# A change to a kernel

A Trainium2 kernel in raw Bass. Each change is traced through the code before it is run; then its result is given, and at the end why.

## The inputs

From the reference program:

~~~python
D_MODEL = 1024
BATCH = 1
SEQ = 128
DEPTH = 2
DEC_BATCH = 1
DEC_SEQ = 512
PAST_LEN = 128
GRID_W = 64
HEAD_DIM = 64
N_HEADS = 8
N_KV_HEADS = 2
GROUP = N_HEADS // N_KV_HEADS
ATTN_W = N_HEADS * HEAD_DIM
KV_W = N_KV_HEADS * HEAD_DIM
WINDOW = 128
BLOCK = 128
HY_W = 512
FILT_EMB = 33
FILT_BANDS = (FILT_EMB - 1) // 2
FILT_HIDDEN = 64
D_FF = 2816
CONV_W = 3
ROPE_BASE = 10000.0
LN_EPS = 1e-5
DEEPNORM_ALPHA = (2 * DEPTH) ** 0.25
DEEPNORM_BETA = (8 * DEPTH) ** -0.25
IN_COLS = ATTN_W + 2 * KV_W + 3 * HY_W + 2 * D_MODEL
SPLITS = [ATTN_W, ATTN_W + KV_W, ATTN_W + 2 * KV_W, ATTN_W + 2 * KV_W + 3 * HY_W,
          ATTN_W + 2 * KV_W + 3 * HY_W + D_MODEL]
kernel_name = 'hybrid_dit_swa_hyena_deepnorm_step'
~~~

The reference program's inputs, by name, type and shape:

~~~text
x_prompt: float32 [1, 128, 1024]
x_sample: float32 [1, 512, 1024]
cache_k: float32 [1, 2, 128, 2, 64]
cache_v: float32 [1, 2, 128, 2, 64]
c: float32 [1, 1024]
c_ctx: float32 [1024]
w_ada: float32 [2, 1024, 6144]
b_ada: float32 [2, 6144]
w_in: float32 [2, 1024, 4352]
attn_sink: float32 [2, 8]
hy_conv_w: float32 [2, 3, 1536]
hy_conv_b: float32 [2, 1536]
filt_w1: float32 [2, 33, 64]
filt_b1: float32 [2, 64]
filt_freq1: float32 [2, 64]
filt_w2: float32 [2, 64, 64]
filt_b2: float32 [2, 64]
filt_freq2: float32 [2, 64]
filt_w3: float32 [2, 64, 1024]
hy_bias: float32 [2, 512]
w_pa: float32 [2, 512, 1024]
w_pb: float32 [2, 512, 1024]
w_out: float32 [2, 1024, 1024]
ln1_g: float32 [2, 1024]
ln1_b: float32 [2, 1024]
w_up: float32 [2, 1024, 5632]
ffn_conv_w: float32 [2, 3, 2816]
ffn_conv_b: float32 [2, 2816]
w_down: float32 [2, 2816, 1024]
ln2_g: float32 [2, 1024]
ln2_b: float32 [2, 1024]
~~~

## The kernel

This version passes the check below. Parts that the changes do not touch are left out, as marked.

~~~python
import math
from contextlib import ExitStack
import numpy as np
import concourse.bass as bass
from concourse import mybir
F32 = mybir.dt.float32
F32R = mybir.dt.float32r
BF16 = mybir.dt.bfloat16
ACT = mybir.ActivationFunctionType
ALU = mybir.AluOpType
P = 128
D_MODEL, DEPTH = 1024, 2
# ... lines 13 to 17 left out
KD = D_MODEL // P
NB = (SEQ + DEC_SEQ) // P
ROW = SEQ + DEC_SEQ + 4
HALF = ROW // 2
# ... lines 22 to 50 left out
def stream():
    order = [(0, "pre", 0), (0, "pre", 1)] + [(0, "ada", s) for s in (6, 4, 7, 5)]
    for layer in range(DEPTH):
# ... lines 54 to 70 left out
assert not _due and DEPTH == 2
PAR = {}
NPAR = 0
for _name, _n in (("b_ada", 48), ("hy_w", 36), ("hy_b", 12), ("hy_bias", 4), ("ln1_g", 8),
                  ("ln1_b", 8), ("ln2_g", 8), ("ln2_b", 8), ("ff_w", 66), ("ff_b", 22),
# ... lines 76 to 88 left out
EVENTS = dict(
# ... lines 90 to 100 left out
    mean_mm=4, mean_sq=4, stat_mm=4, ln_var=4, ln_sqrt=4, ln_rstd=4, ln_mid=4 * KD, ln_norm=4 * KD,
# ... lines 102 to 107 left out
def half(h):
    return slice(HALF * h, HALF * (h + 1))
def groups(h):
    return ((0, C0, C0 + SEQ), (1, L0, HALF)) if h == 0 else ((1, HALF, ROW - 1),)
# ... lines 112 to 123 left out
class Counts:
# ... lines 125 to 134 left out
    def due(self, event, n):
        return self.layer * EVENTS[event] + CREDIT.get(event, 0) + n
# ... lines 137 to 140 left out
    def end(self):
        for e, n in self.n.items():
            assert e == self.order or n == DEPTH * EVENTS[e], (e, n, EVENTS[e])
def _program(nc, A):
    st = ExitStack()
    sem = {n: st.enter_context(nc.semaphore(n)) for n in EVENTS}
    for n in ("raw0", "raw1", "ada_mm", "row_first", "col_mm", "ada_t",
# ... lines 148 to 154 stand in the diff
        return where.enter_context(nc.sbuf_tensor(name, shape, dt))
    x = sb("x", [P, KD, ROW])
    raw = [sb(f"w_raw{i}", [P, CHUNK]) for i in range(2)]
    whi = [sb(f"w_hi{i}", [P, CHUNK], F32R) for i in range(2)]
    wlo = [sb(f"w_lo{i}", [P, CHUNK], F32R) for i in range(2)]
    par = sb("par", [P, -(-NPAR // 16) * 16])
    ident = sb("ident", [P, P])
    rot = sb("rot", [P, P])
    ones = sb("ones", [P, P])
# ... lines 164 to 178 left out
    with ExitStack() as s:
        win = sb("windows", [P, 10, HY_W], F32, s)
        w3 = sb("w3", [P, DEPTH, 2 * HY_W], F32, s)
# ... lines 182 to 236 left out
    with ExitStack() as s:
        sums = sb("sums", [P, 2, ROW], F32, s)
# ... lines 239 to 266 left out
    g_kept = nc.dram_tensor("g_kept", (DEPTH, P, PAIRS, 2, HY_W), F32, kind="Internal").ap()
# ... lines 268 to 270 left out
    ax = st.enter_context(nc.psum_tensor("aux_psum", [P, 4, 512], F32))
    def pair(i):
        return gp[:, 2 * (i % 2):2 * (i % 2) + 2, 0:HALF]
# ... lines 274 to 283 left out
        at = C0 if b == 0 else L0 + P * (b - 1)
        return slice(at, at + P)
    def u_cols(b):
        at = L0 + 2 * P * ((b - 1) // 2) + (b - 1) % 2
# ... lines 288 to 292 left out
    parc = lambda name, i: par[:, PAR[name] + i:PAR[name] + i + 1]
# ... lines 294 to 333 left out
    def early_bank(n, hf):
        where, at = EARLY_BANKS[n]
        return (gp, ax)[where][:, at + hf, 0:HALF]
    def early_pair(n):
        where, at = EARLY_BANKS[n]
        return (gp, ax)[where][:, at:at + 2, 0:HALF]
# ... lines 340 to 349 left out
    mm, tr = nc.tensor.matmul, nc.tensor.transpose
    block = st.enter_context(nc.Block())
    @block.sync
    def _(sp):
        lane = Counts(None)
        due = lane.due
        for dst, src in ((w1, "w1"), (feat, "feat"), (mlpv, "mlpv"), (w2, "w2")):
            sp.dma_start(dst[:, :], A[src]).then_inc(sem["mlp_in"], 16)
        sp.dma_start(cs[:, :, :], A["cond"]).then_inc(sem["cond_in"], 16)
        sp.dma_start(ident[:, :], A["ident"]).then_inc(sem["ident_in"], 16)
        sp.wait_ge(sem["mlp_in"], 16 * 4)
        for n, (L, what, i) in enumerate(STREAM):
            lane.start(L)
            if n in (1, 2):
                for c in ((0,), (1, 2, 3))[n - 1]:
                    sp.dma_start(ada_home[c][:, :], A["ada"][c]).then_inc(sem[f"ada_in{c}"], 16)
            if n >= 2:
                before = STREAM[n - 2]
                if before[1] == "pre":
                    sp.wait_ge(sem["pre_split"], n - 1)
                elif before[1] == "ada" and before[0] == 0 and before[2] < ADA_ROWS:
                    sp.wait_ge(sem["ada_mm"], before[2] + 1)
                elif before[1] == "ada":
                    sp.wait_ge(sem["ada_t"], 4 * (ADA_LATER.index((before[0], before[2])) + 1))
                else:
                    sp.wait_ge(sem["w_split"], NG * before[0] + CREDIT["w_split"] + before[2] + 1)
# ... lines 376 to 379 left out
            elif GEMM[i][0] in "FI":
                src, w = A["".join(map(str, GEMM[i]))], width(i)
            else:
                src, w = A["w_" + GEMM[i][0]][L, GEMM[i][1]], width(i)
                if GEMM[i][0] == "proj" and GEMM[i][1] < EARLY:
                    src = src[:, w:2 * w]
# ... lines 386 to 392 stand in the diff
    def _(pe):
        pe.sem_inc(sem["down_mm"], CREDIT["down_mm"])
        def ada(c):
            gi = c // 2
            if c % 2 == 0 and gi >= 2:
                pe.wait_ge(sem["row_first"], gi - 1)
# ... lines 399 to 405 left out
            for i in range(4):
                kk = 4 * (c % 2) + i
                last = mm(gp[0:2, gi % 2, :], cs[:, kk, :], w[:, 512 * i:512 * (i + 1)],
                          start=kk == 0, stop=kk == KD - 1)
            last.then_inc(sem["ada_mm"], 1)
        def mlp(lay, n):
            a, b = ((0, 512), (512, 1024), (1024, NT))[n]
            i = 3 * lay + n
            if lay:
                pe.wait_ge(sem["mlp_sin"], n + 1)
            mm(mlp_bank(lay, n)[:, 0:b - a], (w1, w2)[lay][:, :], (feat, h1T)[lay][:, a:b], start=True, stop=True)\
                .then_inc(sem["mlp_mm"], 1)
        def filter_rows(l, n0, n1):
            for n in range(n0, n1):
# ... lines 420 to 423 left out
                mm(ax[:, i % 4, :], h2T[:, at:at + P], w3[:, l, HY_W * (n % 2):HY_W * (n % 2 + 1)],
                   start=True, stop=True).then_inc(sem["filt_mm"], 1)
        def g_spectrum(l, pair_):
# ... lines 427 to 429 left out
            for o in range(2):
# ... lines 431 to 435 left out
                for kb, pl in enumerate(places):
                    blk = 4 * (pair_ % 3) + 2 * o + kb
                    cols_ = slice(P * blk, P * (blk + 1))
                    for n, (w, v) in enumerate(((whi, vhi0), (whi, vlo0), (wlo, vhi0))):
                        last = mm(gp[:, 2 + r % 2, :], w[s][:, cols_], v[:, pl, :],
# ... lines 441 to 446 left out
        pe.wait_ge(sem["cond_ready"], 1)
        ada(0)
        pe.wait_ge(sem["mlp_sin"], 6)
# ... lines 450 to 472 left out
        pe.wait_ge(sem["ident_in"], 16)
# ... lines 474 to 479 left out
        due, raised, now, slot_of = lane.due, lane.raised, lane.now, lane.slot_of
        def tile(g, c, blocks, off, moving, event, ready=None):
# ... lines 482 to 486 left out
            for kk in range(blocks):
                if ready:
                    ready(kk)
                for n, (w, lo) in enumerate(((whi[s], False), (whi[s], True), (wlo[s], False))):
                    for hf in range(2):
                        last = mm(gp[:, 2 * (t % 2) + hf, 0:HALF],
                                  w[:, off + P * kk:off + P * (kk + 1)],
                                  moving(kk, lo)[:, hf * HALF:(hf + 1) * HALF],
                                  start=kk == 0 and n == 0, stop=kk == blocks - 1 and n == 2)
            last.then_inc(sem[event], raised(event))
        def tile_half(g, c, blocks, off, moving, event, hf, ready=None):
            t, s = TILES.index((g, c)), slot_of(g)
            for kk in range(blocks):
                if ready:
                    ready(kk)
                for n, (w, lo) in enumerate(((whi[s], False), (whi[s], True), (wlo[s], False))):
                    last = mm(gp[:, 2 * (t % 2) + hf, 0:HALF],
                              w[:, off + P * kk:off + P * (kk + 1)], moving(kk, lo)[:, half(hf)],
                              start=kk == 0 and n == 0, stop=kk == blocks - 1 and n == 2)
            last.then_inc(sem[event], raised(event))
        def tile_both(g, c, blocks, off, moving, event, ready=None):
# ... lines 508 to 512 left out
            for kk in range(blocks):
                if ready:
                    ready(kk)
                for n, (w, lo) in enumerate(((whi[s], False), (whi[s], True), (wlo[s], False))):
                    for hf in range(2):
                        last = mm(gp[:, 2 * (t % 2) + hf, 0:HALF],
                                  w[:, off + P * kk:off + P * (kk + 1)], moving(kk, lo)[:, half(hf)],
# ... lines 520 to 522 left out
        def opening(g0, event, banks, free, base, between):
            for hf in range(2):
                for p_ in range(2):
# ... lines 526 to 533 left out
                    for kk, cs_ in steps:
                        if p_ == 0:
                            pe.wait_ge(sem["h_ready"], due("h_ready", base + KD * hf + kk + 1))
                        for c in cs_:
                            for n, (w, lo) in enumerate(((whi[s], False), (whi[s], True), (wlo[s], False))):
                                last = mm(banks(c, p_, hf), w[:, P * (KD * c + kk):P * (KD * c + kk + 1)],
                                          (hlo if lo else hhi)[:, kk, half(hf)],
# ... lines 541 to 543 left out
                        if hf == 0 and p_ == 0:
                            between(kk)
        def both(g, moving, event, ready, each=False):
            t0, s = TILES.index((g, 0)), slot_of(g)
            steps = [(0, 0), (0, 1)] + [x for kk in range(KD - 2) for x in ((1, kk), (0, kk + 2))] + [(1, KD - 2), (1, KD - 1)]
            for c, kk in steps:
# ... lines 550 to 554 left out
                for n, (w, lo) in enumerate(((whi[s], False), (whi[s], True), (wlo[s], False))):
                    for hf in range(2):
                        last = mm(gp[:, 2 * ((t0 + c) % 2) + hf, 0:HALF],
                                  w[:, P * (KD * c + kk):P * (KD * c + kk + 1)],
                                  moving(kk, lo)[:, hf * HALF:(hf + 1) * HALF],
# ... lines 560 to 562 left out
        def z_half(g, hf):
# ... lines 564 to 567 left out
            for kk in range(KD):
                for n, (w, src) in enumerate(((whi[s], hhi), (whi[s], hlo), (wlo[s], hhi))):
                    last = mm(gp[:, 2 * (t % 2) + hf, 0:HALF], w[:, P * kk:P * (kk + 1)], src[:, kk, half(hf)],
# ... lines 571 to 586 left out
        def qk(b, n0, n1):
            for n in range(n0, n1):
# ... lines 589 to 594 left out
                for kd, f, m in KEYS[b]:
                    rhs = {"own": lambda: k[pr, 0, CTX], "ctx": lambda: kcT[pr, :],
                           "lat": lambda: k[pr, 0, L0 + P * f:L0 + P * (f + m)]}[kd]()
                    last = mm(ax[:, n % 4, at:at + P * m], q[pr, j, tok(b)], rhs, start=True, stop=True)
# ... lines 599 to 605 left out
        def pv(b, n):
# ... lines 607 to 610 left out
            for kb, (kd, i) in enumerate(key_blocks[b]):
                v = cache_v if kd == "ctx" else vtok[:, 0 if kd == "own" else 1 + i, :]
                last = mm(ax[:, 2, HD * n:HD * (n + 1)], p_t(n)[:, P * kb:P * (kb + 1)],
# ... lines 614 to 624 left out
        def attn_projected(n):
            s = slot_of(gA)
            for kk in range(4):
                for i, (w, a) in enumerate(((whi, ath), (whi, atl), (wlo, ath))):
                    for hf in range(2):
                        last = mm(early_bank(n, hf), w[s][:, P * (4 * n + kk):P * (4 * n + kk + 1)], a[:, kk, half(hf)],
                                  start=kk == 0 and i == 0, stop=kk == 3 and i == 2)
            last.then_inc(sem["pa_mm"], raised("pa_mm"))
        def spectrum(pair_, places):
            s = slot_of(gF if pair_ < 3 else gF1)
            nk = len(places)
            for o in range(2):
# ... lines 637 to 639 left out
                for kb, pl in enumerate(places):
                    blk = 4 * (pair_ % 3) + 2 * o + kb
                    cols_ = slice(P * blk, P * (blk + 1))
                    for n, (w, lo) in enumerate(((whi, False), (whi, True), (wlo, False))):
                        last = mm(spec_bank(r), w[s][:, cols_], v_part(pl, lo),
                                  start=kb == 0 and n == 0, stop=kb == nk - 1 and n == 2)
                last.then_inc(sem["usp_mm"], raised("usp_mm"))
        def inverse(pair_, slot, first, final):
# ... lines 648 to 653 left out
            for o in (1, 0):
                pe.wait_ge(sem["y_ready"], due("y_ready", 2 * pair_ + 2 - o))
                for j in (3, 0, 1, 2):
                    if first and o and j == 2:
                        pe.wait_ge(sem["cinv_out"], due("cinv_out", 1))
                    at = 256 * (2 * (pair_ - 1) + o)
                    for n, (y, w) in enumerate(((yhi, whi), (yhi, wlo), (ylo, whi))):
# ... lines 661 to 678 stand in the diff
                if L == 0 and hf == 0:
                    pe.wait_ge(sem["gsp_late"], 5 + p_)
                if hf:
                    pe.wait_ge(sem["qkv_out"], due("qkv_out", 2 * p_ + 2))
                elif L:
                    for m in (KD - 2, KD - 1):
                        pe.wait_ge(sem["down_out"], lane.prev("down_out", down_i(1, m, p_)))
            def q_between(kk):
                if L and kk == 3:
                    ln_stats(1, 1, lane.prev)
            opening(0, "qkv_mm", lambda c, p_, hf: gp[:, 2 * c + p_, 0:HALF], q_free, 0, q_between)
            h_gemm(2, 1, "qkv_mm")
            h_gemm(3, 1, "qkv_mm")
            def rotated(at):
# ... lines 693 to 695 left out
                mm(ax[:, at % 4, :], rot[:, :], src, start=True, stop=True).then_inc(sem["rot_mm"], raised("rot_mm"))
# ... lines 697 to 766 left out
            for j in range(NHY):
                for o in range(2):
                    cols_ = slice(P * (8 + o), P * (9 + o))
                    for n, (y, w) in enumerate(((yhi, whi), (yhi, wlo), (ylo, whi))):
                        last = mm(ax[:, 2, P * j:P * (j + 1)], y[:, 0, o, P * j:P * (j + 1)], w[s][:, cols_],
# ... lines 772 to 798 left out
            for hf in range(2):
                for m in range(4, KD):
# ... lines 801 to 803 left out
                    between = None
                    if hf and m == 4:
                        between = lambda kk: ln_stats(0, 0, due) if kk == 5 else None
                    pe.wait_ge(sem["out_out"], due("out_out", out_i(m - 2, hf)))
                    tile_half(g, m % 2, KD, m % 2 * KD * P, m_mov, "out_mm", hf, between)
# ... lines 809 to 814 left out
            def up_between(kk):
                if kk == 5:
                    ln_stats(0, 1, due)
            for hf in range(2):
                if hf == 0:
                    opening(at_g("up", 0), "up_mm",
                            lambda c, p_, h: ax[:, 2 * p_, 0:HALF] if c and h else gp[:, 2 * c + p_, 0:HALF],
# ... lines 822 to 829 left out
                    tile_both(g, 0, FH, 0, a_mov, "down_mm", a_in if m == 0 else None)
            for hf in range(2):
                for m in range(KD - 2, KD):
                    g = at_g("down", KD + m)
                    if hf == 0:
                        pe.wait_ge(sem["w_split"], due("w_split", g + 1))
# ... lines 836 to 844 stand in the diff
        lane = Counts("act_order")
        due, raised, now, slot_of = lane.due, lane.raised, lane.now, lane.slot_of
        run = nc.scalar.activation
        act.wait_ge(sem["mlp_in"], 16 * 4)
        act.dma_start(w3[:, 0, :], A["w3"][0]).then_inc(sem["w3_in"], 16)
        act.dma_start(win[:, 0:4, :], A["window"][:, 0:4, :]).then_inc(sem["win_first_in"], 16)
        act.dma_start(win[:, 4:10, :], A["window"][:, 4:10, :]).then_inc(sem["win_rest_in"], 16)
        act.dma_start(w3[:, 1, :], A["w3"][1]).then_inc(sem["w3_next_in"], 16)
        for dst, src in ((mask_in, "mask"), (rot, "rot"), (ones, "ones")):
# ... lines 854 to 857 left out
        run(cs[:, :, :], cs[:, :, :], ACT.Silu).then_inc(sem["cond_ready"], 1)
# ... lines 859 to 881 left out
        def sine(i):
            dst = (h1T, h2T)[i // 3]
            a, b = ((0, 512), (512, 1024), (1024, NT))[i % 3]
            act.wait_ge(sem["mlp_arg"], i + 1)
            run(dst[:, a:b], dst[:, a:b], ACT.Sin, scale=WHOLE_TURN).then_inc(sem["mlp_sin"], 1)
# ... lines 887 to 956 left out
        def square(w, m, h=None):
            cols_ = slice(0, ROW) if h is None else half(h)
            ev, n = ("out_out", out_i(m, h or 0)) if w == 0 else ("down_out", down_i(1, m, h or 0))
            act.wait_ge(sem[ev], due(ev, n + (h is None)))
            if m >= 3:
                act.wait_ge(sem["sum2_out"], due("sum2_out", sum_i(w, m - 2, h or 0)))
            dst = sq[:, m % 2, cols_] if m else sums[:, 1, cols_]
            run(dst, x[:, m, cols_], ACT.Square).then_inc(sem["sq_out"], raised("sq_out"))
        def mean_square(w, h):
            act.wait_ge(sem["mean_mm"], due("mean_mm", 2 * w + h + 1))
            run((m2_mid, m2_last)[w][:, half(h)], ax[:, h, 0:HALF], ACT.Square, scale=1 / D_MODEL)\
                .then_inc(sem["mean_sq"], raised("mean_sq"))
        def root_rows(w, h):
            act.wait_ge(sem["ln_var"], due("ln_var", 2 * w + h + 1))
            r = ax[:, 2 + h, 0:HALF]
            run(r, r, ACT.Sqrt).then_inc(sem["ln_sqrt"], raised("ln_sqrt"))
        def h_make(base, h, d, sh, sc_):
# ... lines 974 to 979 left out
            run(hhi[:, d, half(h)], hsrc[:, d % 2, half(h)], ACT.Copy).then_inc(sem["h_hi"], raised("h_hi"))
# ... lines 981 to 994 left out
        def q_half(t, h):
            act.wait_ge(sem["qkv_mm"], due("qkv_mm", 4 * h + t + 1))
            run(q[:, t, half(h)], gp[:, 2 * (t % 2) + t // 2, 0:HALF], ACT.Copy).then_inc(sem["qkv_out"], raised("qkv_out"))
        for L in range(DEPTH):
# ... lines 999 to 1028 left out
            if L == 0:
                act.wait_ge(sem["g_spill"], 16 * PAIRS * DEPTH)
# ... lines 1031 to 1034 left out
            def z_rows(i, c):
# ... lines 1036 to 1045 left out
                run(two(dst), src, ACT.Identity, bias=parc("hy_b", zi),
                    scale=parc("hy_w", 3 * zi + 1)).then_inc(sem["z_acc"], raised("z_acc"))
# ... lines 1048 to 1142 left out
            square(0, 0)
            square(0, 1)
            split(at_g("out", 2))
            square(0, 2)
            square(0, 3)
            split(at_g("out", 3))
            for m in range(4, KD):
                square(0, m, 0)
# ... lines 1151 to 1155 left out
            for d in range(KD):
                act.wait_ge(sem["ln_norm"], due("ln_norm", d + 1))
                h_make(H_FFN, 0, d, SH2, SC2)
                if d in (1, 2, 4, 5):
                    square(0, (4, 5, 6, 7)[(1, 2, 4, 5).index(d)], 1)
# ... lines 1161 to 1163 left out
            for d in range(KD):
                act.wait_ge(sem["ln_norm"], due("ln_norm", KD + d + 1))
# ... lines 1166 to 1176 left out
            for hf in range(2):
# ... lines 1178 to 1186 left out
                for m in range(KD):
# ... lines 1188 to 1190 left out
                    if hf and m < KD - 2:
                        square(1, m)
            square(1, KD - 2, 0)
            square(1, KD - 1, 0)
            if L + 1 < DEPTH:
# ... lines 1196 to 1198 left out
            if L + 1 < DEPTH:
# ... lines 1200 to 1202 left out
                act.wait_ge(sem["mod_next"], L + 1)
                act.wait_ge(sem["pads_h"], due("pads_h", 4))
                for d in range(KD):
                    act.wait_ge(sem["ln_norm"], due("ln_norm", 2 * KD + d + 1))
                    h_make(H_NEXT, 0, d, SH1, SC1)
                    if d == 1:
                        square(1, KD - 2, 1)
                    if d == 5:
                        square(1, KD - 1, 1)
# ... lines 1212 to 1216 left out
                for d in range(KD):
                    act.wait_ge(sem["ln_norm"], due("ln_norm", 3 * KD + d + 1))
                    h_make(H_NEXT, 1, d, SH1, SC1)
                    if d == 2 or d == KD - 1:
                        lane.start(L + 1)
                        for t in ((0, 1) if d == 2 else (2, 3)):
                            q_half(t, 0)
                        lane.start(L)
            else:
                for h in range(2):
# ... lines 1227 to 1238 stand in the diff
        lane = Counts("dve_order")
        due, raised, now, slot_of = lane.due, lane.raised, lane.now, lane.slot_of
        V = nc.vector
        TT, TS, STT = V.tensor_tensor, V.tensor_scalar, V.scalar_tensor_tensor
        for n in ("w_split", "m_ready"):
            dve.sem_inc(sem[n], CREDIT[n])
        n_ord = [0]
        def sine_arg(lay, n):
            a, b = ((0, 512), (512, 1024), (1024, NT))[n]
            dve.wait_ge(sem["mlp_mm"], 3 * lay + n + 1)
            arg, turn = (h1T, h2T)[lay][:, a:b], turns[:, 0:b - a]
            TS(arg, mlp_bank(lay, n)[:, 0:b - a], mlpv[:, 2 * lay:2 * lay + 1], freq[:, lay:lay + 1],
               ALU.add, ALU.mult).then_inc(sem["mlp_order"], 1)
            n_ord[0] += 1
            dve.wait_ge(sem["mlp_order"], n_ord[0])
            TS(turn, arg, MAGIC, -MAGIC, ALU.add, ALU.add).then_inc(sem["mlp_order"], 1)
            n_ord[0] += 1
            dve.wait_ge(sem["mlp_order"], n_ord[0])
            TT(arg, arg, turn, ALU.subtract).then_inc(sem["mlp_arg"], 1)
# ... lines 1258 to 1266 left out
        def modulation(v, sums_, bias):
            STT(mod[:, KD * v:KD * (v + 1), :], sums_.rearrange("p (j g) -> p j g", g=2),
                float(v in (1, 4)), bias.unsqueeze(2).to_broadcast([P, KD, 2]), ALU.add, ALU.add).then_inc(sem["mod_done"], raised("mod_done"))
        def ada_t(to, c):
# ... lines 1271 to 1273 left out
            for t in (2 * c, 2 * c + 1):
                for gr in range(2):
# ... lines 1276 to 1281 left out
                    V.tensor_tensor_reduce(out=ada_out[:, :] if first else
                                           ax[:, 2 * gr:2 * gr + 2, :].rearrange("p a b -> p (a b)"),
                                           in0=raw[n % 2][:, D_MODEL * (t % 2):D_MODEL * (t % 2 + 1)],
                                           in1=crow[:, gr, :], scale=1.0, scalar=0.0, op0=ALU.mult,
                                           op1=ALU.add, accum_out=dst).then_inc(sem["ada_t"], 1)
# ... lines 1287 to 1289 left out
        def first_modulation():
# ... lines 1291 to 1295 left out
            STT(mod[:, KD:KD + split_at, :], gp[:, 0, 2 * KD:4 * ADA_ROWS].rearrange("p (j g) -> p j g", g=2), 1.0,
                pairs(0, split_at), ALU.add, ALU.add).then_inc(sem["mlp_order"], 1)
# ... lines 1298 to 1300 left out
            dve.wait_ge(sem["mlp_order"], n_ord[0])
            STT(late, late, 1.0, pairs(split_at, KD), ALU.add, ALU.add).then_inc(sem["mod_done"], raised("mod_done"))
        def filter_blocks(l):
            for m in range(5):
# ... lines 1305 to 1308 left out
                for n in (2 * m, 2 * m + 1):
                    i = 10 * l + n
                    dve.wait_ge(sem["filt_mm"], i + 1)
                    TT(fprod[:, n % 2, :], ax[:, i % 4, :], win[:, n, :], ALU.mult).then_inc(sem["filt_out"], 1)
# ... lines 1313 to 1321 left out
                TT(ssum[:, max(m - 1, 0), :], fprod[:, 0, :], fprod[:, 1, :], ALU.add)\
# ... lines 1323 to 1331 left out
            for n in range(4):
                a, b, op = ((0, 2, ALU.add), (1, 3, ALU.add), (0, 2, ALU.subtract), (1, 3, ALU.subtract))[n]
# ... lines 1334 to 1343 left out
        for lay in range(2):
            TS(freq[:, lay:lay + 1], mlpv[:, 2 * lay + 1:2 * lay + 2], 1 / (2 * math.pi), None, ALU.mult)\
                .then_inc(sem["mlp_order"], 1)
            n_ord[0] += 1
        dve.wait_ge(sem["mlp_order"], n_ord[0])
# ... lines 1349 to 1355 left out
        V.memset(AG1[:, 0:KD], ALPHA).then_inc(sem["mlp_order"], 1)
        V.memset(AG1[:, KD:2 * KD], 0.0).then_inc(sem["mlp_order"], 1)
# ... lines 1358 to 1378 left out
        def over_norm(v, g, b, event, by):
# ... lines 1380 to 1382 left out
            TT(tmp, sc_, wide(b), ALU.mult).then_inc(sem["dve_order"], raised("dve_order"))
            dve.wait_ge(sem["dve_order"], now("dve_order"))
            TT(sh, sh, tmp, ALU.add).then_inc(sem["dve_order"], raised("dve_order"))
            TT(sc_, sc_, wide(g), ALU.mult).then_inc(sem[event], by)
        def taps(rows, accs, ws, event):
            for tap, a in ((0, 0), (2, 2)):
                for i, (z, acc, w) in enumerate(zip(rows, accs, ws)):
                    if tap and i == 0:
                        dve.wait_ge(sem["dve_order"], now("dve_order"))
                    STT(acc[:, 1:ROW - 1], z[:, a:a + ROW - 2], w(tap), acc[:, 1:ROW - 1],
                           ALU.mult, ALU.add).then_inc(sem[event if tap else "dve_order"], raised(event if tap else "dve_order"))
        def conv(i):
            dve.wait_ge(sem["z_acc"], due("z_acc", 2 * i + 2))
            if i < 4:
                taps([zt[:, c, :] for c in range(2)], [ca[:, c, :] for c in range(2)],
                     [lambda tp, z=z: parc("hy_w", 3 * z + tp) for z in (4 + i, 8 + i)], "z_out")
                dve.wait_ge(sem["z_out"], now("z_out"))
                TT(xu[:, i, :], ca[:, 0, :], ca[:, 1, :], ALU.mult).then_inc(sem["xu_ready"], raised("xu_ready"))
            else:
                z0 = 2 * (i - 4)
                taps([zt[:, c, :] for c in range(2)], [x0c[:, z0 + c, :] for c in range(2)],
                     [lambda tp, z=z: parc("hy_w", 3 * z + tp) for z in (z0, z0 + 1)], "z_out")
        def rope(r):
# ... lines 1406 to 1410 left out
            TT(row, row, trig[:, 0, :], ALU.mult).then_inc(sem["dve_order"], raised("dve_order"))
            TT(tmp, ax[:, at % 4, :], trig[:, 1, :], ALU.mult).then_inc(sem["dve_order"], raised("dve_order"))
            dve.wait_ge(sem["dve_order"], now("dve_order"))
            TT(row, row, tmp, ALU.add).then_inc(sem["rot_out"], raised("rot_out"))
        def scores(b, n0, n1):
            nk = len(key_blocks[b]) * P
            for n in range(n0, n1):
                dve.wait_ge(sem["qk_mm"], due("qk_mm", NH * b + n + 1))
                V.tensor_tensor_reduce(out=sc[:, n, 0:nk], in0=ax[:, n % 4, 0:nk],
                                          in1=mask[:, P * MASK_AT[b]:P * MASK_AT[b] + nk], scale=1.0,
                                          scalar=-3e38, op0=ALU.add, op1=ALU.max,
                                          accum_out=small[:, n:n + 1]).then_inc(sem["qk_out"], raised("qk_out"))
        def soft(b):
# ... lines 1424 to 1430 left out
            STT(small[:, 8:16], small[:, 0:8], HD ** -0.5, sink, ALU.mult, ALU.max).then_inc(sem["dve_order"], raised("dve_order"))
            dve.wait_ge(sem["dve_order"], now("dve_order"))
            TS(small[:, 16:24], small[:, 8:16], -1.0, None, ALU.mult).then_inc(sem["dve_order"], raised("dve_order"))
# ... lines 1434 to 1436 left out
        def tpv(b):
            nk = len(key_blocks[b]) * P
            dve.wait_ge(sem["exp_out"], due("exp_out", NH * (b + 1)))
            TT(small[:, 48:56], small[:, 40:48], small[:, 32:40], ALU.add).then_inc(sem["dve_order"], raised("dve_order"))
# ... lines 1441 to 1452 left out
            TT(osb[:, :].rearrange("p (n d) -> p n d", d=HD),
                  ax[:, 2, :].rearrange("p (n d) -> p n d", d=HD),
                  small[:, 56:64].unsqueeze(2).to_broadcast([P, NH, HD]), ALU.mult).then_inc(sem["osb_out"], raised("osb_out"))
# ... lines 1456 to 1461 left out
        def x0_tap(c, tap):
# ... lines 1463 to 1468 left out
            STT(acc, zt[:, c, tap:tap + ROW - 2], parc("hy_w", 3 * (2 + c) + tap), acc,
                ALU.mult, ALU.add).then_inc(sem[event], raised(event))
        def residual(m, t, gate, event, h):
            parts = groups(h)
            for n, (gr, a, b) in enumerate(parts):
                last = n == len(parts) - 1
                STT(x[:, m, a:b], gp[:, 2 * (t % 2) + h, a - HALF * h:b - HALF * h], mod[:, gate + m, gr:gr + 1],
                    x[:, m, a:b], ALU.mult, ALU.add)\
# ... lines 1477 to 1485 left out
        def sum2(w, m, h=None):
            cols_ = slice(0, ROW) if h is None else half(h)
            dve.wait_ge(sem["sq_out"], due("sq_out", sq_i(w, m, h or 0)))
            if m > 1:
                dve.wait_ge(sem["sum2_out"], now("sum2_out"))
            if m == 1:
                STT(sums[:, 1, cols_], sums[:, 1, cols_], LN_EPS * D_MODEL / P, sq[:, 1, cols_], ALU.add, ALU.add)\
# ... lines 1493 to 1499 stand in the diff
            STT(r, r, 1 / D_MODEL, (m2_mid, m2_last)[w][:, half(h)], ALU.mult, ALU.subtract)\
# ... lines 1501 to 1508 stand in the diff
            V.reciprocal(r, r).then_inc(sem["ln_rstd"], raised("ln_rstd"))
# ... lines 1510 to 1522 stand in the diff
            taps([gz[:, sl, :]], [ga[:, sl, :]], [lambda tp: parc("ff_w", 3 * jj + tp)], "up_taps")
        def up_mul(jj):
            sl = jj % 2
            dve.wait_ge(sem["up_gelu"], due("up_gelu", jj + 1))
            dve.wait_ge(sem["up_mm"], due("up_mm", 2 * jj + 6))
            if jj < 2:
                TT(ga[:, sl, half(0)], ga[:, sl, half(0)], gp[:, 2 + jj, 0:HALF], ALU.mult).then_inc(sem["dve_order"], raised("dve_order"))
                TT(ga[:, sl, half(1)], ga[:, sl, half(1)], ax[:, 2 * jj, 0:HALF], ALU.mult).then_inc(sem["up_out"], raised("up_out"))
            else:
                TT(two(ga[:, sl, :]), two(ga[:, sl, :]), pair(TILES.index((at_g("up", jj), 1))), ALU.mult)\
                    .then_inc(sem["up_out"], raised("up_out"))
            lo(actl[:, jj % FH, :], ga[:, sl, :], acth[:, jj % FH, :], "act_hi", jj + 1, "act_ready")
        for L in range(DEPTH):
            lane.start(L)
            dve.wait_ge(sem["params_in"], due("params_in", 16))
            if L == 0:
                g_rows_late(4, 8)
                dve.wait_ge(sem["mask_done"], 1)
# ... lines 1541 to 1553 left out
            if L == 0:
                dve.wait_ge(sem["g_spill"], 16 * PAIRS * DEPTH)
# ... lines 1556 to 1575 left out
            for n in range(4):
                a, b, op = ((0, 2, ALU.add), (1, 3, ALU.add), (0, 2, ALU.subtract), (1, 3, ALU.subtract))[n]
# ... lines 1578 to 1584 left out
            for p_ in range(3):
# ... lines 1586 to 1589 left out
                TT(prod[:, 0, :], ur, gr, ALU.mult).then_inc(sem["dve_order"], raised("dve_order"))
                if p_:
                    dve.wait_ge(sem["y_ready"], due("y_ready", 2 * p_))
                TT(us[:, 0, :], ur, gi, ALU.mult).then_inc(sem["usp_out"], raised("usp_out"))
                dve.wait_ge(sem["usp_mm"], due("usp_mm", 2 * p_ + 2))
                TT(us[:, 1, :], ui, gr, ALU.mult).then_inc(sem["dve_order"], raised("dve_order"))
                TT(prod[:, 1, :], ui, gi, ALU.mult).then_inc(sem["usp_out"], raised("usp_out"))
# ... lines 1597 to 1599 left out
                TT(us[:, 0, :], us[:, 0, :], us[:, 1, :], ALU.add).then_inc(sem["dve_order" if real else "y_src"], raised("dve_order" if real else "y_src"))
# ... lines 1601 to 1615 left out
            for j in range(NHY):
                STT(xu[:, j, CTX], xu[:, j, CTX], parc("hy_bias", j), ax[:, 2, P * j:P * (j + 1)],
                       ALU.mult, ALU.add).then_inc(sem["cinv_out" if j == 3 else "dve_order"], raised("cinv_out" if j == 3 else "dve_order"))
            for o in range(2):
# ... lines 1620 to 1624 left out
                TT(first, first, spec_bank(8 + o), ALU.add).then_inc(sem["usp_out"], raised("usp_out"))
            dve.wait_ge(sem["usp_out"], now("usp_out"))
            dve.wait_ge(sem["y_ready"], due("y_ready", 6))
            for at in range(2):
# ... lines 1629 to 1633 left out
                for to, a, b in ((prod[:, 0, :], ur, gr), (prod[:, 1, :], ui, gi), (us[:, 0, :], ur, gi), (us[:, 1, :], ui, gr)):
                    TT(to, a, b, ALU.mult).then_inc(sem["dve_order"], raised("dve_order"))
                dve.wait_ge(sem["dve_order"], now("dve_order"))
                TT(ur, prod[:, 0, :], prod[:, 1, :], ALU.subtract).then_inc(sem["dve_order"], raised("dve_order"))
                TT(ui, us[:, 0, :], us[:, 1, :], ALU.add).then_inc(sem["dve_order"], raised("dve_order"))
            dve.wait_ge(sem["dve_order"], now("dve_order"))
            for at, op in ((0, ALU.add), (1, ALU.subtract)):
# ... lines 1641 to 1648 left out
            TT(xu[:, :, CTX], xu[:, :, CTX], x0c[:, :, CTX], ALU.mult).then_inc(sem["dve_order"], raised("dve_order"))
# ... lines 1650 to 1652 left out
            for j in range(NHY):
                rows = xu[:, j, LAT].rearrange("p (a t b) -> p a b t", a=2, b=2)
                same, turned = (ax[:, j, 256 * a:256 * (a + 1)].rearrange("p (b t) -> p b t", b=2) for a in range(2))
                for a in range(2):
                    STT(rows[:, a], rows[:, a], parc("hy_bias", j), same, ALU.mult, ALU.add)\
                        .then_inc(sem["dve_order"], raised("dve_order"))
                dve.wait_ge(sem["dve_order"], now("dve_order"))
                for a, op in ((0, ALU.add), (1, ALU.subtract)):
# ... lines 1661 to 1664 left out
            for j in range(NHY):
                TT(xu[:, j, LAT], xu[:, j, LAT], x0c[:, j, LAT], ALU.mult).then_inc(sem["hy_src"], raised("hy_src"))
# ... lines 1667 to 1671 left out
            for m in range(KD):
# ... lines 1673 to 1679 left out
                for c in range(2):
                    dve.wait_ge(sem["gate_out"], due("gate_out", 2 * m + c + 1))
                    if m < EARLY and c == 0:
                        dve.wait_ge(sem["pa_out"], due("pa_out", m + 1))
                        TT(gates[:, 0, :], gates[:, 0, :], early[:, m, :], ALU.mult).then_inc(sem["dve_order"], raised("dve_order"))
                        continue
                    dve.wait_ge(sem["proj_mm"], due("proj_mm", proj_i(m, c)))
                    TT(two(gates[:, c, :]), two(gates[:, c, :]), pair(TILES.index((g + 1, c if m >= EARLY else 0))), ALU.mult)\
# ... lines 1688 to 1690 left out
                TT(gates[:, 0, :], gates[:, 0, :], gates[:, 1, :], ALU.add).then_inc(sem["m_src"], raised("m_src"))
# ... lines 1692 to 1695 left out
            TS(AG2, par[:, PAR["ln1_g"]:PAR["ln1_g"] + 2 * KD], ALPHA, None, ALU.mult).then_inc(sem["aff_ffn"], 1)
# ... lines 1697 to 1709 left out
            ln_rstd(0, 0, lambda: out_row(4, 1))
            for d in range(KD):
                ln_mul(0, 0, d)
# ... lines 1713 to 1726 left out
            ln_rstd(0, 1)
            for d in range(KD):
                ln_mul(0, 1, d)
# ... lines 1730 to 1735 left out
            for hf in range(2):
# ... lines 1737 to 1748 left out
                for m in range(KD - 2 * hf):
# ... lines 1750 to 1759 left out
                    if hf and m == 1 and L + 1 < DEPTH:
# ... lines 1761 to 1766 left out
                        over_norm(0, par[:, PAR["ln2_g"]:PAR["ln2_g"] + KD], par[:, PAR["ln2_b"]:PAR["ln2_b"] + KD],
                                  "mod_next", 1)
                        TS(AG1, par[:, PAR["ln2_g"]:PAR["ln2_g"] + 2 * KD], ALPHA, None, ALU.mult).then_inc(sem["aff_next"], 1)
# ... lines 1770 to 1774 left out
            ln_rstd(1, 0)
            following = L + 1 < DEPTH
            for d in range(KD):
                ln_mul(1, 0, d)
                if d == 0:
                    down_row(1, 6, 1)
                if d < 2 and following:
# ... lines 1782 to 1798 stand in the diff
        lane = Counts("pool_order")
        due, raised, now, slot_of = lane.due, lane.raised, lane.now, lane.slot_of
        G = nc.gpsimd
        for a, e in ((0, 1), (C0 + SEQ, L0), (ROW - 1, ROW)):
            G.memset(x[:, :, a:e], 0.0).then_inc(sem["x_zero"], 1)
        def zero_pads(bufs, event):
# ... lines 1805 to 1809 left out
        def scaled(by, gate_rows):
            for d in range(KD):
                if gate_rows:
                    pool.wait_ge(sem["hg_ready"], due("hg_ready", d + 1))
                G.tensor_scalar(x[:, d, :], x[:, d, :], by[:, d:d + 1], by[:, KD + d:KD + d + 1], ALU.mult, ALU.add)\
                    .then_inc(sem["x_scaled"], raised("x_scaled"))
        def h_lo(base, h, d):
            n = base + KD * h + d + 1
            pool.wait_ge(sem["h_hi"], due("h_hi", n + KD if base else n))
            G.tensor_tensor(hlo[:, d, half(h)], hsrc[:, d % 2, half(h)], f32(hhi[:, d, half(h)]), ALU.subtract)\
# ... lines 1820 to 1826 left out
        def g_combine(l):
# ... lines 1828 to 1832 left out
            for o in range(2):
                G.tensor_tensor(g_first[:, o, :], gst[:, 3, o, :], gst[:, 4, o, :], ALU.add).then_inc(sem["g_halves"], 1)
# ... lines 1835 to 1838 left out
        def sum1(w, m, h=None):
            cols_ = slice(0, ROW) if h is None else half(h)
# ... lines 1841 to 1844 left out
            G.tensor_tensor(sums[:, 0, cols_], x[:, 0, cols_] if m == 1 else sums[:, 0, cols_], x[:, m, cols_], ALU.add)\
                .then_inc(sem["sum1_out"], raised("sum1_out"))
        for L in range(DEPTH):
            lane.start(L)
            if L == 0:
                pool.dma_start(par[:, 0:NPAR], A["par"][L]).then_inc(sem["params_in"], 16)
                pool.wait_ge(sem["consts_in"], 16 * 3)
                G.tensor_copy(mask[:, :], mask_in[:, :]).then_inc(sem["mask_done"], 1)
                pool.dma_start(crow[:, :, :], A["cond_rows"]).then_inc(sem["cond_rows_in"], 16)
                pool.wait_ge(sem["mask_done"], 1)
                pool.wait_ge(sem["mlp_arg"], 6)
# ... lines 1856 to 1880 left out
            pool.wait_ge(sem["g_spill"], 16 * PAIRS * DEPTH)
# ... lines 1882 to 1894 left out
            if L:
                pool.wait_ge(sem["aff_next"], L)
# ... lines 1897 to 1914 left out
            pool.wait_ge(sem["aff_ffn"], L + 1)
            scaled(AG2, False)
            if L + 1 < DEPTH:
# ... lines 1918 to 1924 left out
            if L + 1 < DEPTH:
                pool.wait_ge(sem["aff_next"], L + 1)
                pool.wait_ge(sem["mod_next"], L + 1)
# ... lines 1928 to 1947 left out
    kk = np.arange(SEQ // 2)
# ... lines 1949 to 1961 left out
    for add in (0, 2):
# ... lines 1963 to 2015 left out
    at = [DEC_SEQ // 2 * a + 2 * np.arange(P) + b for a in range(2) for b in range(2)]
# ... lines 2017 to 2027 left out
        d, kk, n = w.shape
# ... lines 2029 to 2096 left out
~~~

## The check

Each version is built for the chip and then run in the instruction-level simulator with its race detector on. The run must end, and the outputs must be finite and agree with the reference within bounds. A version can fail by a data race, a semaphore race, a deadlock, NaN or inf, wrong values, a read of memory that it has not written, or a refusal by the build. The simulator fills memory that was never written with NaN and refuses most reads of bytes that still belong to an earlier tile.

## Change 1, to the kernel above

~~~diff
--- before.py
+++ after.py
@@ -148,7 +148,7 @@
               "cond_rows_in", "cond_rows", "gsp_late", "b_next_in", "cond_in", "x_in", "mlp_in", "consts_in", "x_zero",
               "w3_in", "w3_next_in", "ada_in0", "ada_in1", "ada_in2", "ada_in3", "win_first_in", "win_rest_in", "pre_hi", "pre_split", "filt_mm", "filt_out", "filt_order",
               "gs_src", "g_halves", "gs_hi", "gs_ready", "gsp_mm", "gsp_out", "g_spill", "g_first_in", "g_mid_in", "g_odd_in", "g_last_in",
-              "cond_ready", "mod_next", "aff_ffn", "aff_next", "x_norm", "ident_in", "mlp_mm", "mlp_arg", "mlp_sin", "mlp_order", "mask_done",
+              "cond_ready", "mod_next", "aff_ffn", "aff_next", "x_norm", "x_norm_end", "ident_in", "mlp_mm", "mlp_arg", "mlp_sin", "mlp_order", "mask_done",
               "y_dma"):
         sem[n] = st.enter_context(nc.semaphore(n))
     def sb(name, shape, dt=F32, where=st):
@@ -386,7 +386,10 @@
             sp.dma_start(raw[n % 2][:, 0:w], src).then_inc(sem[f"raw{n % 2}"], 16)
         for h in range(2):
             for d in range(KD):
-                sp.wait_ge(sem["x_norm"], KD * h + d + 1)
+                if h and d >= KD - 2:
+                    sp.wait_ge(sem["x_norm_end"], d + 3 - KD)
+                else:
+                    sp.wait_ge(sem["x_norm"], KD * h + d + 1)
                 sp.dma_start(A["y_columns"][d, :, half(h)], x[:, d, half(h)]).then_inc(sem["y_dma"], 16)
         sp.wait_ge(sem["y_dma"], 16 * 2 * KD)
     @block.tensor
@@ -661,18 +664,22 @@
                         last = mm(out(j), y[:, ys, o, P * j:P * (j + 1)], parts(w[slot][:, at:at + 256]),
                                   start=first and o == 1 and n == 0, stop=final and o == 0 and n == 2)
             last.then_inc(sem["linv_mm"], raised("linv_mm"))
-        def ln_stats(w, h, at):
+        def ln_sums(w, h, at):
             pe.wait_ge(sem["sum1_out"], at("sum1_out", sum_i(w, KD - 2, h)))
             pe.wait_ge(sem["sum2_out"], at("sum2_out", sum_i(w, KD - 2, h)))
+            mm(ax[:, h, 0:HALF], ones[:, :], sums[:, 0, half(h)], start=True, stop=False)
+            mm(ax[:, 2 + h, 0:HALF], ones[:, :], sums[:, 1, half(h)], start=True, stop=False)
+        def ln_last(w, h, at):
             ev, n = ("out_out", out_i(KD - 1, h)) if w == 0 else ("down_out", down_i(1, KD - 1, h))
             pe.wait_ge(sem[ev], at(ev, n))
-            mm(ax[:, h, 0:HALF], ones[:, :], sums[:, 0, half(h)], start=True, stop=False)
             mm(ax[:, h, 0:HALF], ones[:, :], x[:, KD - 1, half(h)], start=False, stop=True)\
                 .then_inc(sem["mean_mm"], raised("mean_mm"))
             pe.wait_ge(sem["sq_out"], at("sq_out", sq_i(w, KD - 1, h)))
-            mm(ax[:, 2 + h, 0:HALF], ones[:, :], sums[:, 1, half(h)], start=True, stop=False)
             mm(ax[:, 2 + h, 0:HALF], ones[:, :], sq[:, (KD - 1) % 2, half(h)], start=False, stop=True)\
                 .then_inc(sem["stat_mm"], raised("stat_mm"))
+        def ln_stats(w, h, at):
+            ln_sums(w, h, at)
+            ln_last(w, h, at)
         for L in range(DEPTH):
             lane.start(L)
             def q_free(hf, p_):
@@ -836,9 +843,11 @@
                     between = None
                     if hf and m == KD - 2:
                         between = lambda kk: ln_stats(1, 0, due) if kk == 5 else None
+                    if hf and m == KD - 1 and L + 1 == DEPTH:
+                        between = lambda kk: ln_sums(1, 1, due) if kk == 8 else None
                     pe.wait_ge(sem["down_out"], due("down_out", down_i(1, m - 2, hf)))
                     tile_half(g, 0, FH, 0, a_mov, "down_mm", hf, between)
-        ln_stats(1, 1, due)
+        ln_last(1, 1, due)
         lane.end()
     @block.scalar
     def _(act):
@@ -1227,12 +1236,12 @@
                     if h:
                         mean_square(1, 1)
                         root_rows(1, 1)
-                    for d in range(KD):
+                    for d in range(KD - 2 * h):
                         act.wait_ge(sem["ln_norm"], due("ln_norm", (2 + h) * KD + d + 1))
                         run(x[:, d, half(h)], x[:, d, half(h)], ACT.Identity, bias=parc("ln2_b", d),
                             scale=parc("ln2_g", d)).then_inc(sem["x_norm"], 1)
-                        if h == 0 and d in (1, 5):
-                            square(1, (KD - 2, KD - 1)[d // 4], 1)
+                        if h == 0 and d in (0, 5):
+                            square(1, KD - 1 if d else KD - 2, 1)
         lane.end()
     @block.vector
     def _(dve):
@@ -1493,7 +1502,11 @@
                     .then_inc(sem["sum2_out"], raised("sum2_out"))
             else:
                 TT(sums[:, 1, cols_], sums[:, 1, cols_], sq[:, m % 2, cols_], ALU.add).then_inc(sem["sum2_out"], raised("sum2_out"))
-        def ln_rstd(w, h, before_root=None):
+        def ln_rstd(w, h, before_root=None, centred=0):
+            if centred:
+                dve.wait_ge(sem["mean_mm"], due("mean_mm", 2 * w + h + 1))
+                for d in range(centred):
+                    centre(w, h, d)
             dve.wait_ge(sem["stat_mm"], due("stat_mm", 2 * w + h + 1))
             dve.wait_ge(sem["mean_sq"], due("mean_sq", 2 * w + h + 1))
             r = ax[:, 2 + h, 0:HALF]
@@ -1501,8 +1514,8 @@
                 .then_inc(sem["dve_order"], raised("dve_order"))
             dve.wait_ge(sem["dve_order"], now("dve_order"))
             TS(r, r, LN_EPS, None, ALU.max).then_inc(sem["ln_var"], raised("ln_var"))
-            centre(w, h, 0)
-            centre(w, h, 1)
+            centre(w, h, centred)
+            centre(w, h, centred + 1)
             if before_root:
                 before_root()
             dve.wait_ge(sem["ln_sqrt"], due("ln_sqrt", 2 * w + h + 1))
@@ -1510,13 +1523,13 @@
         def centre(w, h, d):
             STT(x[:, d, half(h)], ax[:, h, 0:HALF], -1 / D_MODEL, x[:, d, half(h)], ALU.mult, ALU.add)\
                 .then_inc(sem["ln_mid"], raised("ln_mid"))
-        def ln_mul(w, h, d):
+        def ln_mul(w, h, d, centred=0):
             if d == 0:
                 dve.wait_ge(sem["ln_rstd"], now("ln_rstd"))
             dve.wait_ge(sem["ln_mid"], due("ln_mid", (2 * w + h) * KD + d + 1))
             TT(x[:, d, half(h)], x[:, d, half(h)], ax[:, 2 + h, 0:HALF], ALU.mult).then_inc(sem["ln_norm"], raised("ln_norm"))
-            if d + 2 < KD:
-                centre(w, h, d + 2)
+            if d + centred + 2 < KD:
+                centre(w, h, d + centred + 2)
         def up_act(jj):
             sl = jj % 2
             dve.wait_ge(sem["up_acc"], due("up_acc", jj + 3))
@@ -1782,17 +1795,23 @@
                     lane.start(L + 1)
                     split_halves(0, (d,))
                     lane.start(L)
-                if d == 3:
+                if d == (3 if following else 2):
                     sum2(1, 6, 1)
-                if d == 4:
+                if d == (4 if following else 5):
                     down_row(1, 7, 1)
             if following:
                 lane.start(L + 1)
                 split_halves(1)
                 lane.start(L)
-            ln_rstd(1, 1)
+            ahead = 0 if following else 5
+            ln_rstd(1, 1, None, ahead)
             for d in range(KD):
-                ln_mul(1, 1, d)
+                ln_mul(1, 1, d, ahead)
+            if not following:
+                for d in range(KD - 2, KD):
+                    dve.wait_ge(sem["ln_norm"], due("ln_norm", 3 * KD + d + 1))
+                    TS(x[:, d, half(1)], x[:, d, half(1)], parc("ln2_g", d), parc("ln2_b", d), ALU.mult, ALU.add)\
+                        .then_inc(sem["x_norm_end"], 1)
         lane.end()
     @block.gpsimd
     def _(pool):
~~~

### Trace

**1. The hunks in order.**
- Semaphore list: adds `x_norm_end`.
- Sync engine: the output DMAs for h=1, d=6,7 wait on `x_norm_end`; the other 14 wait on `x_norm`.
- PE: `ln_stats` becomes `ln_sums` (opens banks ax[h] and ax[2+h]) plus `ln_last` (closes both).
- PE, down phase: in the last layer, `ln_sums(1, 1)` runs inside the half-1 tile m=7 at kk==8, and `ln_last(1, 1)` runs at the end.
- ScalarE: h=1 normalises only d=0..5; the square of row 6 moves from after d=1 to after d=0.
- VectorE `ln_rstd`: `centred` rows are centred after a wait on `mean_mm` alone. `centre` and `ln_mul` indices shift.
- VectorE tail: in the last layer `sum2(1,6,1)` moves to d=2, `down_row(1,7,1)` to d=5, `ahead` is 5, and two `TS` operations finish rows 6 and 7.

**2. Output semaphores.** ScalarE increments `x_norm` 8 times for h=0 and 6 times for h=1, 14 in all. Sync waits for 1..8 and then 9..14. For d=6, `d + 3 - KD` is 1, and for d=7 it is 2. VectorE raises `x_norm_end` once after each row, in that order. Each `TS` waits for `ln_norm` at 3·KD+7 or 3·KD+8, so it reads a finished product. Both pointer scalars are F32 slices of `par`, and x is F32 SBUF, so the operands are legal. ScalarE no longer touches rows 6 and 7 of half 1. The arithmetic x·g + b matches the Identity with scale and bias.

**3. The split accumulation.** Do the groups disturb each other? For h=1, `ln_sums` opens ax[1] and ax[3]; `ln_last` adds x[7] into ax[1] and sq[1] into ax[3], with `start=False`. The Trainium skill's PSUM page says that a first matmul clears bits over its own bank only. Between open and close, tile m=7 writes one gp bank, a different tensor, so the partial sums survive. The reordering inside `ln_stats` (ax[2+h] opened before the `sq_out` wait) also keeps two separate banks.

**4. Are ax[1] and ax[3] free at kk==8?** Their last printed users are the (0,1) statistics of this layer. VectorE reads them in `centre` and `ln_mul`; those products feed half 1 of h, and from there the up and down GEMMs. The sum2 wait is also on a later VectorE increment. The up opening's ax use, `ax[:, 2 * p_, 0:HALF]`, is banks 0 and 2. The half-0 statistics now in use occupy ax[0] and ax[2]. That leaves both target banks free.

**5. Can the wait inside tile 7 deadlock?** FH appears as `jj % FH`, with its value in unseen lines; 2816/128 = 22 blocks and two down passes suggest 11, which includes kk=8.
- PE at kk==8 needs `sum2_out` and `sum1_out` for row 6, half 1.
- VectorE d=0: `ln_mul`, then `down_row(1,6,1)`, fed by tile 6, which PE issued before tile 7.
- ScalarE d=0: x_norm, then `square(1, 6, 1)`, needing that down row and the earlier sum2 of row 4.
- VectorE d=1: `ln_mul`. At d=2: `ln_mul`, then `sum2(1,6,1)`, fed by that square. PE resumes.
- VectorE d=5: `ln_mul`, then `down_row(1,7,1)`, which waits on tile 7, now able to end.
- ScalarE d=5: needs `ln_norm` 2·KD+6, raised before that down row; then it squares row 7.

The half-0 statistics come from tile 6 at kk==5, before all of this. Pool's order around `sum1(1,6,1)` is in omitted lines; the body's printed part shows no dependence on row 7. No cycle appears. The orders of sq_out, sum2_out and down_out are unchanged.

**6. Counts of the centring.** With `centred=5`: centres 0..4 come first, then 5 and 6 after `ln_var`, then `ln_mul(1,1,0,5)` tests 0+5+2 < 8 and centres 7. At d=1 the test is 8 < 8, false. That makes eight `ln_mid` increments in row order, as the waits expect. With `ahead=0` layer 0 is unchanged.

**7. Are rows 0..4 free when centred early?** Their squares were consumed by sum2 before `mean_mm`, since `ln_sums` waits for sum2 of row 6. Pool's reads precede the sum1 wait of the same function. PE reads only x[7]. Row 7 is centred after the `stat_mm` wait, so its square is finished. The SBUF side holds.

**8. What else reads ax[1] then?** ScalarE runs `mean_square(1, 1)`: `act.wait_ge(sem["mean_mm"], ... 4)` then `run((m2_mid, m2_last)[w][:, half(h)], ax[:, h, 0:HALF], ACT.Square, ...)`. VectorE runs `dve.wait_ge(sem["mean_mm"], due("mean_mm", 2 * w + h + 1))`, again 4, and then five times `STT(x[:, d, half(h)], ax[:, h, 0:HALF], ...)`. Both read bank ax[1], all 128 partitions, released by the same increment.

Does anything order them? Before the change, VectorE waited for `mean_sq` ahead of its first centre. Now that wait follows the five centres. `ln_norm` 3·KD orders only what precedes: ScalarE finishes row 7 of half 0, then starts the square while VectorE, just past its last half-0 `ln_mul`, starts centring. `mean_mm` can rise around VectorE's d=6 and d=7, since it needs only `down_row(1,7,1)` at d=5 and one matmul. Five reads of 322 columns take about 1.7 µs at one column a cycle, so the ScalarE read can fall within them.

The PSUM page states that ScalarE-read with VectorE-read on one bank and quadrant raises `PSUM_COLLISION` and returns wrong data. Hence the pair is an unordered bank conflict, though no bytes are changed by either.

**9. The neighbouring bank.** PE's last matmul writes ax[3] during the centres of ax[1]. Those banks differ. VectorE's variance step on ax[3] waits `stat_mm`; ScalarE's root waits `ln_var`. That side is ordered.

**10. Weighing.** Counts, deadlock, values and SBUF hazards close on the printed lines. The one open place is step 8: the early centres against `mean_square(1, 1)` on ax[1], where the ordering wait on `mean_sq` now comes too late. A detector that looks only for a write would let two reads through, which leaves real doubt. By the hardware rule the forecast is a PSUM bank conflict.

Verdict before the run: it fails with a data race (chance of passing: 40 in 100).

### Result

The version failed with a data race.

~~~text
PsumBankConflict: PSUM bank conflict (core 0): Activation READ(aux_psum) and the earlier DVE READ(aux_psum) both use PSUM bank 5, partitions 0-31, and nothing orders them: the earlier instruction is DVE instruction #1729 and engine Activation is only synchronized with DVE instructions through #1724.
Prior Instruction I-19225 : DVE TensorScalarPtr out=[dt.float32@x_set+2898:[[5152, 128], [1, 322]]] in=[dt.float32@aux_psum_set+512:[[2048, 128], [1, 322]], -0.0009765625, dt.float32@x_set+2898:[[5152, 128], [1, 322]]] op0=AluOpType.mult reverse0=False op1=AluOpType.add reverse1=False apply_transpose=False is_tensor_scalar_addr=False is_scalar_tensor_tensor=True is_tensor_tensor_scan=False negate_second_output=False  update:S[ln_mid]++1
Current Instruction I-16102 : ACT Activation wait:S[mean_mm]>=8 out=[dt.float32@mean_squares_end_set+322:[[644, 128], [1, 322]]] in=[dt.float32@aux_psum_set+512:[[2048, 128], [1, 322]], 0, 0.0009765625, 0] func=ActivationFunctionType.Square  update:S[mean_sq]++1
~~~

## Trying a fix

Step 8 found this. Bank 5 is `ax[:, 1]`; `x_set+2898` is row 4, half 1, the fifth early `centre`, DVE #1729. Activation's `mean_square(1, 1)`, released by `mean_mm>=8`, knows DVE only through #1724. The repair puts `mean_sq` before the early centres.

~~~diff
--- before.py
+++ after.py
@@ -1506,4 +1506,5 @@
             if centred:
                 dve.wait_ge(sem["mean_mm"], due("mean_mm", 2 * w + h + 1))
+                dve.wait_ge(sem["mean_sq"], due("mean_sq", 2 * w + h + 1))
                 for d in range(centred):
                     centre(w, h, d)
~~~

The five centres now start after ScalarE's read of bank 5 has ended, yet still ahead of the `stat_mm` wait. No count changes. `mean_square(1, 1)` needs `mean_mm` and ScalarE's half-0 rows, whose `ln_norm` increments precede this wait, so no cycle arises. The later `mean_sq` wait stays for `centred=0`. The remaining risk is a second fault in the reordered tail or in the early `ln_sums`, resting on left-out lines; the printed ones show none. Chance of passing: 90 in 100.

The patched version passed the check.

The pass confirms that the five early centres conflicted only with `mean_square(1, 1)` under the check; no chip run of the patched version is shown. The patch cures the fault. It gives up the overlap of those centres with the square's read, but still starts them ahead of the `stat_mm` wait. The kept `mean_mm` wait is redundant, since `mean_sq` at that count implies it. The printed code shows no other place to mend.

## Why change 1 failed

Two engines' accesses to one PSUM bank and quadrant have to be ordered even when both only read. The rule comes from the message and the Trainium skill's PSUM page. By that page a chip would raise the error when the two reads overlap in time; no chip run is shown. Before the change, the `mean_sq` wait in `ln_rstd` stood ahead of every centre and kept them behind the square.

The trace in hindsight. Step 8 decided it, naming the pair, the bank and the displaced `mean_sq` wait.

Step 8 is false in one number: it gives both `mean_mm` waits as 4 ("again 4"), which is the argument; the waits are for 8, since `due` adds 4 for layer 1. Step 2 has the same slip: "`ln_norm` at 3·KD+7 or 3·KD+8" is 31 or 32 as an argument, but the waits are for 63 and 64. Steps 5 and 8 do the same with `ln_norm` "2·KD+6" and "3·KD", 22 and 24 as arguments, where the waits are for 54 and 56. None of these slips touches the ordering argument. Step 2 is also false where it says that ScalarE no longer touches rows 6 and 7 of half 1: it no longer scales them, but `square(1, KD - 1 if d else KD - 2, 1)` still reads both, as step 5 has it. Both squares end before `stat_mm` is raised, and rows 6 and 7 are centred after that wait, so no hazard follows.

Step 5 rested on a guess for FH, on the body of `down_row` and on Pool's order, all left out. The result settles step 10's doubt whether the checker counts two reads: it does. The patched version, alike in all other lines, clears the rest for the simulator.

To carry over. When work on a PSUM bank is moved ahead of an existing wait, check whether that wait kept another engine's access to the same bank and quadrant apart, even where both accesses only read.
